# A change to a kernel

A Trainium2 kernel in Tile. Each change is traced through the code before it is run; then its result is given, and at the end why.

## The inputs

From the reference program:

~~~python
D_MODEL = 2048
BATCH = 1
SEQ = 256
DEPTH = 1
CHUNK = 64
Q_BLOCK = 128
ROPE_THETA = 500000.0
EPS = 1e-6
NEG_INF = -1e30
N_BRANCHES = 2
MLA_HEADS = 8
MLA_NOPE = 128
MLA_ROPE = 64
MLA_V = 128
MLA_Q_RANK = 512
MLA_KV_RANK = 256
DSA_HEADS = 8
DSA_KV_HEADS = 2
DSA_GROUP = DSA_HEADS // DSA_KV_HEADS
DSA_HEAD_DIM = 128
DSA_ROT = DSA_HEAD_DIM // 4
IDX_HEADS = 16
IDX_DIM = 64
IDX_ROT = IDX_DIM // 4
DSA_TOPK_MAX = 256
PEER_HEADS = 8
PEER_N_KEYS = 128
PEER_N_EXPERTS = PEER_N_KEYS * PEER_N_KEYS
PEER_KEY_DIM = 128
PEER_TOPK = 16
PEER_TOKEN_BLOCK = 128
IN_SIZES = (
    MLA_Q_RANK,
    MLA_KV_RANK,
    MLA_ROPE,
    DSA_HEADS * DSA_HEAD_DIM,
    DSA_KV_HEADS * DSA_HEAD_DIM,
    DSA_KV_HEADS * DSA_HEAD_DIM,
    IDX_HEADS * IDX_DIM,
    IDX_DIM,
    IDX_HEADS,
    N_BRANCHES * D_MODEL,
)
IN_WIDTH = sum(IN_SIZES)
D_MIX = D_MODEL
MLSTM_WIDTH = D_MIX // 2
MLSTM_HEADS = 4
MLSTM_HEAD_DIM = MLSTM_WIDTH // MLSTM_HEADS
MLSTM_CHUNK = 128
CONV_WIDTH = 4
def setup_inputs(seed=0):
    out = dict(first_inputs(seed))
    for name, value in second_inputs(seed + 1).items():
        if name != "x":
            out[name + "_2"] = value
    return out
def setup_inputs(seed=0):
    import zlib
    import numpy as np
    out = dict(_drawn_inputs(seed))
    spreads = {}
    factors = {}
    for name, (base, spread) in spreads.items():
        noise = np.random.default_rng([zlib.crc32(name.encode()), seed]).standard_normal(out[name].shape)
        drawn = base * np.exp(spread * noise) if base else spread * noise
        out[name] = __import__('jax').numpy.asarray(drawn.astype(out[name].dtype))
    for name, factor in factors.items():
        out[name] = (out[name] * factor).astype(out[name].dtype)
    return out
~~~

## The kernel

This version passes the check below. Parts that the changes do not touch are left out, as marked.

~~~python
from contextlib import ExitStack
import numpy as np
import concourse.bass as bass
import concourse.tile as tile
from concourse import mybir
dt = mybir.dt
F32, F32R, F16, U32, I32 = dt.float32, dt.float32r, dt.float16, dt.uint32, dt.int32
AF = mybir.ActivationFunctionType
OP = mybir.AluOpType
AX = mybir.AxisListType
P = 128
T = 256
TB = 2
D = 2048
KD = D // P
EPS = 1e-6
LOW = -3.0e38
SOON = 800
POOL2 = 0
AW0 = 0
AW2 = 0
class Ctx:
    def __init__(self, ctx, tc):
        self.tc, self.nc = tc, tc.nc
        nc = self.nc
        pool = lambda name, bufs, **kw: ctx.enter_context(tc.tile_pool(name=name, bufs=bufs, **kw))
        self.const = pool("const", 1)
        self.state = pool("state", 1)
        self.wp = pool("weights", 2)
        self.ps = pool("psum", 2, space=bass.MemoryType.PSUM)
        it = self.const.tile([P, P], F32, name="iota_f")
# ... lines 32 to 34 left out
        self.ident = self.const.tile([P, P], F32, name="ident")
        nc.vector.tensor_scalar(self.ident, it, 0.0, None, op0=OP.is_equal)
        self.iota = self.const.tile([P, P], F16, name="iota_h")
        nc.gpsimd.iota(self.iota, pattern=[[1, P]], base=0, channel_multiplier=0,
                       allow_small_or_imprecise_dtypes=True)
        self.half_pi = self.const.tile([P, 1], F32, name="half_pi")
        nc.vector.memset(self.half_pi, float(np.pi / 2))
        self.x = self.state.tile([P, TB, D], F32, name="x")
        self.sq = self.state.tile([P, TB, 4], F32, name="x_sq")
        self.sq2 = self.state.tile([P, TB, 4], F32, name="x_sq2")
        self.twice, self.first, self.normed, self.done, self.fused = False, {}, {}, set(), {}
        self.bg = []
        self.late = []
        self.credit = 0.0
# ... lines 49 to 52 left out
    def defer(self, fn):
        self.late.append(fn)
    def flush(self):
        late, self.late = self.late, []
        for fn in late:
            fn()
    def load_x(self, src, tb):
        for c in range(4):
            cc = slice(c * 512, (c + 1) * 512)
            self.nc.sync.dma_start(self.x[:, tb, cc], src[tb * P:(tb + 1) * P, cc])
            self.square(self.x[:, tb, cc], self.sq[:, tb, c:c + 1])
    def square(self, src, dst):
        junk = self.ps.tile([P, 512], F32, name="ps_u", bufs=2)
        self.nc.scalar.activation(junk, src, AF.Square, accum_out=dst)
    def add_x(self, tb, c, ps, last=True):
        xx = self.x[:, tb, c * 512:(c + 1) * 512]
        self.nc.vector.tensor_tensor(xx, xx, ps, op=OP.add)
        if last:
            self.square(xx, self.sq[:, tb, c:c + 1])
    def sum_sq(self, tb, sq):
        ss = self.wp.tile([P, 1], F32, name="ss", bufs=4)
        self.nc.vector.tensor_reduce(ss, sq[:, tb], AX.X, OP.add)
        return ss
    def gain(self, g, pool, tag, bufs):
        gb = pool.tile([P, D], F32, name="gain", tag=tag, bufs=bufs)
        self.nc.gpsimd.dma_start(gb, bass.AP(tensor=g.tensor, offset=g.offset, ap=[[0, P], [1, D]]))
        return gb
    def normed_cols(self, tb, c):
        if tb not in self.normed:
            self.normed[tb] = self.wp.tile([P, D], F32, name="normed", tag="big", bufs=2)
        return self.normed[tb][:, c * 512:(c + 1) * 512]
    def ahead(self, eng, tb, c, gb, src=None):
        cc = slice(c * 512, (c + 1) * 512)
        eng.tensor_tensor(self.normed_cols(tb, c), self.x[:, tb, cc] if src is None else src, gb[:, cc], op=OP.mult)
        self.done.add((tb, c))
    def norm_begin(self, tb):
        v = self.nc.vector
        ss = self.sum_sq(tb, self.sq)
        if self.twice:
            s2 = self.sum_sq(tb, self.sq2)
            e = self.wp.tile([P, 1], F32, name="rs_e", bufs=2)
            v.tensor_scalar(e, ss, EPS / D, EPS * EPS, op0=OP.mult, op1=OP.add)
            rs = self.rsqrt(s2, 1.0 / D, e)
            self.first[tb] = ss
        else:
            rs = self.rsqrt(ss, 1.0 / D)
        for c in range(4):
            cc = slice(c * 512, (c + 1) * 512)
# ... lines 101 to 110 left out
    def step(self, n):
        self.credit = min(self.credit, 0.0) + n
        idle = 0
        while self.credit > 0 and idle < len(self.bg):
            lane = self.bg.pop(0)
            try:
                took = next(lane)
            except StopIteration:
                continue
            self.bg.append(lane)
            self.credit -= took
            idle = 0 if took else idle + 1
    def lane(self):
        chain = []
        def run():
            while True:
                while not chain:
                    yield 0
                x = chain.pop(0)
                if x is None:
                    return
                yield from x
        self.bg.append(run())
        return chain
    def drain(self):
        while self.bg:
            self.credit = 0.0
            self.step(1)
    def behind(self, ins):
        return self.tc.issue_after(getattr(ins, "ins", ins)) if ins is not None else ExitStack()
    def weights(self, src, n=D, pool=0):
        with self.behind(self.last if self.fine > 0 else None):
            if self.ahead_w:
                with self.tc.high_priority(self.ahead_w):
                    return self.weights_now(src, n, pool)
            return self.weights_now(src, n, pool)
    def weights_now(self, src, n, pool):
        nc = self.nc
        hi = self.wp.tile([P, D], F32R, name="w_hi", bufs=2)
        lo = self.wp.tile([P, D], F32R, name="w_lo", bufs=2)
# ... lines 151 to 153 left out
        for a, b in cuts:
            raw = self.wp.tile([P, D // 2], F32, name="w_raw", bufs=4)
            nc.sync.dma_start(raw[:, :b - a], src[:, a:b])
            raws.append(raw)
        for (a, b), raw in zip(cuts, raws):
            nc.scalar.copy(hi[:, a:b], raw[:, :b - a])
# ... lines 160 to 169 left out
    def products(self, items, left, half=None):
        def mm(out, w, h, start, stop):
            a, b = (w, h) if left else (h, w)
            self.nc.tensor.matmul(out, lhsT=a, rhs=b, start=start, stop=stop)
        for i, (out, w, h, start, stop) in enumerate(items):
            mm(out, w[0], h[0], start, False)
            mm(out, w[0], h[1], False, False)
            if half and 4 * i >= 3 * len(items):
                half()
                half = None
        for out, w, h, start, stop in items:
            mm(out, w[1], h[0], False, stop)
    def row_products(self, ps, wh, wl, hh, hl, ks, n, tbs=range(TB), first=0, last=KD - 1, half=None):
        cut = lambda p, j: p[:, j * n:(j + 1) * n]
        tt = lambda tb: slice(tb * P, (tb + 1) * P)
        self.products([(ps[tb], (cut(wh, j), cut(wl, j)), (hh[:, k, tt(tb)], hl[:, k, tt(tb)]), k == first, k == last)
                       for j, k in enumerate(ks) for tb in tbs], False, half)
    def lead_products(self, ps, tiles, hh, hl, kg, n):
        for tb in range(TB):
            for i, (wh, wl) in enumerate(tiles):
                self.row_products(ps, wh, wl, hh, hl, range(i * kg, (i + 1) * kg), n, (tb,))
    def lead_cols(self, src, hh, hl, dst):
        tiles = [self.weights(src[i], pool=1024) for i in range(2)]
        ps = [self.ps.tile([P, T], F32, name="ps_u", bufs=2) for _ in range(TB)]
        self.lead_products(ps, tiles, hh, hl, 8, T)
        pt = self.ps.tile([P, 2, T], F32, name="ps_g", bufs=2)
        for tb in range(TB):
            r = self.wp.tile([P, T], F32, name="lead", tag="two_a", bufs=2)
            self.nc.scalar.copy(r, ps[tb])
            for i in range(2):
                self.nc.tensor.transpose(pt[:, i, tb * P:(tb + 1) * P], r[:, i * P:(i + 1) * P], self.ident)
        for i in range(2):
            dst(i, pt[:, i])
    def split(self, hi, lo, src):
        self.nc.scalar.copy(hi, src)
        self.nc.vector.tensor_tensor(lo, src, hi.bitcast(F32), op=OP.subtract)
    def rstd(self, src, n, name):
        nc = self.nc
        junk = self.ps.tile([P, 512], F32, name="ps_u", bufs=2)
        ss = self.wp.tile([P, 1], F32, name=name, tag="rs", bufs=2)
        nc.scalar.activation(junk[:, :n], src, AF.Square, accum_out=ss)
        return self.rsqrt(ss, 1.0 / n)
    def rsqrt(self, ss, scale, eps=EPS):
        v = self.nc.vector
        m, q, r = (self.wp.tile([P, 1], F32, name=nm, bufs=3) for nm in ("rs_m", "rs_q", "rs_r"))
        v.tensor_scalar(m, ss, scale, eps, op0=OP.mult, op1=OP.add)
        v.tensor_scalar(q.bitcast(I32), m.bitcast(I32), 1, None, op0=OP.logical_shift_right)
        v.tensor_scalar(r.bitcast(I32), q.bitcast(I32), -1.0, float(0x5f3759df), op0=OP.mult, op1=OP.add)
        v.tensor_scalar(m, m, -0.5, None, op0=OP.mult)
        for _ in range(3):
            v.scalar_tensor_tensor(q, r, m, r, op0=OP.mult, op1=OP.mult)
            self.last = v.scalar_tensor_tensor(r, q, 1.5, r, op0=OP.add, op1=OP.mult)
        return r
    def hT(self):
        return (self.state.tile([P, KD, T], F32R, name="hT_hi"),
                self.state.tile([P, KD, T], F32R, name="hT_lo"))
    def norm_T(self):
        with self.tc.high_priority(SOON):
            hh, hl = self.hT()
            for tb in range(TB):
                n = self.normed.pop(tb)
                tt = slice(tb * P, (tb + 1) * P)
                for c in range(4):
                    ps = self.ps.tile([P, 4, P], F32, name="ps_v", bufs=4)
# ... lines 234 to 237 left out
        if self.twice:
            def scale():
                for tb in range(TB):
                    r = self.rsqrt(self.first[tb], 1.0 / D)
                    for c in range(4):
                        o = self.x[:, tb, c * 512:(c + 1) * 512]
                        self.nc.vector.tensor_scalar(o, o, r, None, op0=OP.mult)
                        yield 0.4
            self.bg.append(scale())
            self.twice = False
        return hh, hl
SEL = 16
QP = 768
UP = 768
UN = 14
S0 = 2.8
G0 = 6
NH = 8
HK = NH * SEL
GS = 2.0 ** 15
def peer(K, wq, keys, u, v, g_out, g_next=None, dst=None, later=None):
# ... lines 259 to 261 left out
    rp = ctx.enter_context(K.tc.tile_pool(name="route", bufs=1))
    kt = rp.tile([P, keys.shape[1], P], F32, name="keysT", tag="acts", bufs=4)
    nc.gpsimd.dma_start(kt, keys)
    hh, hl = K.norm_T()
    i1T = rp.tile([P, T], F32, name="i1T")
    i2T = rp.tile([P, T], F16, name="i2T")
    gh = rp.tile([P, T], F16, name="g_hi")
    gl = rp.tile([P, T], F16, name="g_lo")
    iota16 = rp.tile([P, SEL], F32, name="iota16")
    nc.vector.tensor_copy(iota16, K.iota[:, :SEL])
    vals = rp.tile([P, TB, 2 * NH, SEL], F32, name="vals")
    idx = rp.tile([P, TB, 2 * NH, SEL], U32, name="idx")
    def top16(vals, idx, s):
        nc.vector.max(vals[:, 0:8], s)
        nc.vector.max_index(idx[:, 0:8], vals[:, 0:8], s)
        nc.vector.match_replace(s, vals[:, 0:8], s, LOW)
        nc.vector.max(vals[:, 8:16], s)
        nc.vector.max_index(idx[:, 8:16], vals[:, 8:16], s)
    def first_tops(S, hp):
        for tb in range(TB):
            top16(vals[:, tb, hp], idx[:, tb, hp], S[:, tb])
            yield 1.0
    def cols(ps, w):
        K.products([(ps, [p[:, k * P:(k + 1) * P] for p in w], (hh[:, k], hl[:, k]), k == 0, k == KD - 1)
                    for k in range(KD)], True)
    chain = K.lane()
    def scores(q, qt):
        halves = 2 if split_heads else 1
        sp = [K.ps.tile([P, TB, P], F32, name="ps_g", bufs=2) for _ in range(halves)]
# ... lines 291 to 298 left out
        for h in range(halves):
            S = rp.tile([P, TB, P], F32, name="scores", bufs=2)
            nc.scalar.copy(S, sp[h])
            chain.append(first_tops(S, halves * q + h))
    def query(q, ps):
        qt = rp.tile([P, T], F32, name="qT", bufs=2)
        nc.scalar.copy(qt, ps)
        scores(q, qt)
    K.lead_cols(wq, hh, hl, query)
    K.step(3.0 if split_heads else 2.0)
    for q in range(2, nq):
        w = K.weights(wq[q], pool=QP)
        ps = K.ps.tile([P, T], F32, name="ps_u", bufs=2)
# ... lines 312 to 315 left out
    RECTS = ((0, 1, 16), (1, 3, 8), (4, 4, 4), (8, 8, 2))
    NC = sum(n * m for _, n, m in RECTS)
    def routing(tb):
# ... lines 319 to 323 left out
        cand = K.wp.tile([P, NH, NC], F32, name="cand", tag="big", bufs=2)
        o = 0
        for a0, n, m in RECTS:
            B = [P, NH, n, m]
# ... lines 328 to 332 left out
        tv = rp.tile([P, NH, SEL], F32, name="tv")
        ti = rp.tile([P, NH, SEL], U32, name="ti")
# ... lines 335 to 337 left out
        new = lambda name, d=F32: rp.tile([P, NH, SEL], d, name=name)
# ... lines 339 to 358 left out
        sm = rp.tile([P, NH], F32, name="sm")
        v.tensor_reduce(sm, dif, AX.X, OP.add)
        v.reciprocal(sm, sm)
        G = dif
# ... lines 363 to 365 left out
        for half, pf in enumerate((p_, m1)):
            oh = K.wp.tile([P, NH, SEL, SEL], F32, name="oh", tag="big", bufs=2)
# ... lines 368 to 371 left out
            nc.gpsimd.tensor_tensor(oh, oh, i4[:, :, half, None, :].to_broadcast([P, NH, SEL, SEL]), op=OP.mult)
            sel.append(oh)
        yield 1.5
        idx2 = rp.tile([P, 2, HK], F32, name="idx2")
# ... lines 376 to 378 left out
        ps = K.ps.tile([P, 4, P], F32, name="ps_g", bufs=2)
# ... lines 380 to 389 left out
    NJ = 64
    TG = 8
    st = {}
    def gates(r, on_pool):
        def prepare(t0):
            oh1 = K.wp.tile([P, TG, P], F16, name="oh1", tag="two_a", bufs=2)
# ... lines 396 to 398 left out
            oh2 = rp.tile([P, TG, NJ], F16, name="oh2", bufs=2)
# ... lines 400 to 402 left out
            rh = rp.tile([P, TG, NJ], F16, name="rh", bufs=2)
            rl = rp.tile([P, TG, NJ], F16, name="rl", bufs=2)
# ... lines 405 to 407 left out
        def use(t0, oh1, rh, rl):
            ps = K.ps.tile([P, TG, NJ], F32, name="ps_g", bufs=2)
# ... lines 410 to 438 left out
    for r in range(2):
        st.update(done=0, groups=0, A=[rp.tile([P, 16, T], F32, name="acts", tag="acts", bufs=4) for _ in range(4)])
        K.bg.append(gates(r, 8 if r else G0))
        for jp in range(NJ // 2):
            if r == 0 and st["groups"] == T // TG and later is not None:
                K.bg.append(later)
                later = None
            ps = K.ps.tile([P, 2, T], F32, name="ps_u", bufs=2)
# ... lines 447 to 454 left out
            if tg:
                tmp = K.wp.tile([P, 2, T], F32, name="act_tmp", tag="two_b", bufs=2)
# ... lines 457 to 464 left out
        if later is not None:
            K.bg.append(later)
            later = None
        end = r == 1
        ext = {}
        for dh in range(2):
            acc = [[K.ps.tile([P, 512], F32, name="ps_v", bufs=4) for _ in range(2)] for _ in range(TB)]
            def tile_v(jp):
                wh, wl = K.weights(v[dh, r * NJ // 2 + jp])
                a = st["A"][jp // 8][:, (2 * jp) % 16:(2 * jp) % 16 + 2]
                ch = K.wp.tile([P, 2, T], F32R, name="coef_hi", tag="two_a", bufs=2)
                cl = K.wp.tile([P, 2, T], F32R, name="coef_lo", tag="two_b", bufs=2)
                K.split(ch, cl, a)
                def mm(tbs, cs):
                    at = lambda jj, c: slice(jj * 1024 + c * 512, jj * 1024 + (c + 1) * 512)
                    tt = lambda tb: slice(tb * P, (tb + 1) * P)
                    K.products([(acc[tb][c], (wh[:, at(jj, c)], wl[:, at(jj, c)]), (ch[:, jj, tt(tb)], cl[:, jj, tt(tb)]),
                                 jp == 0 and jj == 0, jp == NJ // 2 - 1 and jj == 1)
                                for jj in range(2) for tb in tbs for c in cs], False)
                return mm
            def add(tb, c):
                C = 2 * dh + c
                K.add_x(tb, C, acc[tb][c], end)
                if end and dh and dst is None:
                    cc = slice(C * 512, (C + 1) * 512)
                    o, z = K.x[:, tb, cc], ext["z"][:, tb, c * 512:(c + 1) * 512]
                    nc.vector.tensor_tensor(z, o, ext["g"][:, cc], op=OP.mult)
                    K.square(z, K.sq2[:, tb, C:C + 1])
                    K.ahead(nc.vector if c else nc.gpsimd, tb, C, ext["g2"], z)
                    nc.gpsimd.tensor_tensor(o, o, ext["g"][:, cc], op=OP.mult)
            def first_half():
                ext["g"] = K.gain(g_out, rp, "acts", 4)
                if dst is None:
                    ext["g2"] = K.gain(g_next, rp, "acts", 4)
                    ext["z"] = rp.tile([P, TB, 1024], F32, name="gained", tag="acts", bufs=4)
# ... lines 500 to 539 left out
OS = 6
NEG = -1.0e30
TWO_PI_SCALES = (2.0 ** 22, 2.0 ** 11, 1.0)
ROUND = 1.5 * 2.0 ** 23
def two_pi_parts(scale, n=4):
# ... lines 545 to 547 left out
    for _ in range(n):
# ... lines 549 to 553 left out
        p = Fraction(int(rest * Fraction(2) ** -e)) * Fraction(2) ** e
        parts.append(float(p))
        rest -= p
    return parts
def reduce_angle(K, r, n, scales=TWO_PI_SCALES):
    nc = K.nc
    for s in scales:
        nc.vector.tensor_scalar(n, r, 1.0 / (2.0 * np.pi * s), ROUND, op0=OP.mult, op1=OP.add)
        nc.vector.tensor_scalar(n, n, ROUND, None, op0=OP.subtract)
        for c in two_pi_parts(s):
            nc.vector.scalar_tensor_tensor(r, n, -c, r, op0=OP.mult, op1=OP.add)
        yield 2
    nc.vector.tensor_scalar(r, r, 3.1415925, -3.1415925, op0=OP.min, op1=OP.max)
def mix1(K, I):
    nc, tc, ctx = K.nc, K.tc, ExitStack()
    mp = ctx.enter_context(tc.tile_pool(name="mix1", bufs=1))
    wt = lambda shape, name, bufs=2, dtype=F32, tag=None: mp.tile(shape, dtype, name=name, tag=tag or name, bufs=bufs)
    b8 = lambda shape, name, dtype=F32: mp.tile(shape, dtype, name=name, tag="b8", bufs=5)
    ps_g = lambda shape: K.ps.tile(shape, F32, name="ps_g", bufs=2)
    ps_u = lambda shape: K.ps.tile(shape, F32, name="ps_u", bufs=2)
    ps_v = lambda shape: K.ps.tile(shape, F32, name="ps_v", bufs=4)
# ... lines 575 to 583 left out
    K.fine = 2
    tiles = []
    for tb in range(TB):
        K.load_x(I["x"], tb)
        if tb == 0:
            for c in range(4):
# ... lines 590 to 597 left out
                nc.scalar.copy(gb[:, cc], ps)
        tiles.append(K.weights(I["in_cq"][tb], pool=1024))
    for c in range(4):
        K.ahead(nc.gpsimd, 1, c, gb)
# ... lines 602 to 607 left out
    NF = 33
    inv = wt([NF, 1], "inv", 1)
    nc.gpsimd.dma_start(inv, I["rope_inv"])
    posi = K.wp.tile([NF, T], I32, name="posi", tag="two_a", bufs=2)
    pap = I["positions"]
    nc.gpsimd.dma_start(posi, bass.AP(tensor=pap.tensor, offset=pap.offset, ap=[[0, NF], [1, T]]))
    gq = K.wp.tile([P, 512], F32, name="gq", tag="two_b", bufs=2)
    nc.gpsimd.dma_start(gq, bass.AP(tensor=I["mla_q_norm_g"].tensor, offset=I["mla_q_norm_g"].offset, ap=[[0, P], [1, 512]]))
    gkv = K.wp.tile([P, 256], F32, name="gkv", tag="two_b", bufs=2)
    nc.gpsimd.dma_start(gkv, bass.AP(tensor=I["mla_kv_norm_g"].tensor, offset=I["mla_kv_norm_g"].offset, ap=[[0, P], [1, 256]]))
    fsel = K.wp.tile([NF, 3, P], F32, name="rope_sel", tag="big", bufs=2)
# ... lines 619 to 621 left out
    def tables():
        buf = K.wp.tile([NF, 4, T], F32, name="angles", tag="big", bufs=2)
# ... lines 624 to 638 left out
    def rows(src, n, kg, step=2):
        ps = [(ps_g if tiles else ps_v)([P, 512]) for _ in range(TB)]
        if tiles:
            K.lead_products([p[:, :n] for p in ps], tiles, hh, hl, kg, n)
        for i in range(len(tiles), KD // kg):
            wh, wl = K.weights(src[i], kg * n)
            K.row_products([p[:, :n] for p in ps], wh, wl, hh, hl, range(i * kg, (i + 1) * kg), n)
            if i == 1:
                K.flush()
            K.step(step)
        tiles.clear()
        return ps
    def cols(out, w, off, nk, bh, bl):
        K.products([(out, [p[:, off + k * P:off + (k + 1) * P] for p in w], (bh[:, k], bl[:, k]), k == 0, k == nk - 1)
                    for k in range(nk)], True)
    def norm_rows(ps, n, g, dst):
        nk = n // P
        nms = []
        for tb in range(TB):
            r = K.rstd(ps[tb][:, :n], n, "rs")
            nm = K.wp.tile([P, 512], F32, name="normed", tag="two_a", bufs=2)[:, :n]
            nc.vector.scalar_tensor_tensor(nm, ps[tb][:, :n], r, g, op0=OP.mult, op1=OP.mult)
            nms.append(nm)
        def rest():
            for tb, nm in enumerate(nms):
                pt = ps_g([P, 4, P])
                for i in range(nk):
                    nc.tensor.transpose(pt[:, i], nm[:, i * P:(i + 1) * P], K.ident)
                K.split(dst[:, 0, :, tb * P:(tb + 1) * P], dst[:, 1, :, tb * P:(tb + 1) * P], pt[:, :nk])
        K.defer(rest)
    def rope(dst, ps, kind, then=None):
        raw = K.wp.tile([P, T], F32, name="rope_raw", tag="two_a", bufs=2)
        nc.scalar.copy(raw, ps)
        def rest():
            pp = ps_g([P, T])
            nc.tensor.matmul(pp, lhsT=perm[:, kind], rhs=raw, start=True, stop=True)
            m = wt([P, T], "rope_m", 3, tag="one")
            nc.vector.tensor_tensor(m, pp, sinF[:, kind], op=OP.mult)
            nc.gpsimd.tensor_tensor(raw, raw, cosF[:, kind], op=OP.mult)
            nc.vector.tensor_tensor(dst, raw, m, op=OP.add)
            if then:
                then()
        K.defer(rest)
    K.bg.append(tables())
    cqT = b8([P, 2, 4, T], "cqT", F32R)
    ckvT = wt([P, 2, 2, T], "ckvT", 1, F32R, tag="four")
# ... lines 685 to 700 left out
    def in_t(i):
        w = K.weights(I["in_t"][i])
        ps = ps_u([P, T])
        cols(ps, w, 0, KD, hh, hl)
        K.flush()
        return ps
    def pads(dst, ps, kind):
        tmp = K.wp.tile([P, T], F32, name="pad_tmp", tag="two_a", bufs=2)
        def then():
            nc.scalar.copy(dst[0:64, 0], tmp[0:64])
            nc.scalar.copy(dst[64:P, 1], tmp[64:P])
        rope(tmp, ps, kind, then)
    pads(kpe, in_t(0), 0)
    qn = b8([P, 8, T], "q_nope")
    qp = K.wp.tile([P, 4, T], F32, name="q_pe", tag="big", bufs=2)
# ... lines 716 to 741 left out
    def attention(dst, scores, V, scale, bias):
        for hp in range(4):
            pT = wt([P, 2, TB, T], "probsT", 1, tag="four")
            for tb in range(TB):
                n = (tb + 1) * P
                S = ps_v([P, 2, T])
# ... lines 748 to 750 left out
                e = K.wp.tile([P, 2, T], F32, name="probs", tag="two_b", bufs=2)
# ... lines 752 to 785 left out
    def mla_scores(S, h, tb, n):
        tt = slice(tb * P, (tb + 1) * P)
        nc.tensor.matmul(S, lhsT=qn[:, h, tt], rhs=kn[:, h, :n], start=True, stop=False)
        nc.tensor.matmul(S, lhsT=qp[:, h // 2, tt], rhs=kpe[:, h % 2, :n], start=False, stop=True)
    oa = b8([P, 8, T], "o_mla")
    chain = K.lane()
    chain.append(attention(oa, mla_scores, lambda h, kb: va[:, kb, h * P:(h + 1) * P],
                          (128 + 64) ** -0.5, None))
    pads(kix, in_t(1), 2)
    K.step(2)
    iq = K.wp.tile([P, 8, T], F32, name="iq", tag="big", bufs=2)
# ... lines 797 to 825 left out
    K.flush()
    chain.append(indexer())
    dq = b8([P, 8, T], "dq")
    for i in range(8):
        rope(dq[:, i], in_t(12 + i), 1)
        K.step(3)
    def dsa_scores(S, h, tb, n):
        nc.tensor.matmul(S, lhsT=dq[:, h, tb * P:(tb + 1) * P], rhs=dkT[:, h // 4, :n], start=True, stop=True)
# ... lines 834 to 838 left out
    def gate(i, dst):
        w = K.weights(I["in_gates"][i])
        ps = ps_u([P, T])
        cols(ps, w, 0, KD, hh, hl)
        nc.scalar.activation(dst, ps, AF.Sigmoid)
# ... lines 844 to 848 left out
    for src in (oa, ob):
        hi, lo = b8([P, 8, T], "o_hi", F32R), b8([P, 8, T], "o_lo", F32R)
        K.split(hi, lo, src)
        oT.append((hi, lo))
    for i in range(KD):
        g1 = wt([P, T], "gate1", 3, tag="one")
# ... lines 855 to 868 left out
def out_proj(K, src, hh, hl, gb, order=(0, 1, 2, 3), per=1, ready=None):
    nc = K.nc
    for c0 in range(0, 4, per):
        ps = [[K.ps.tile([P, 512], F32, name="ps_v", bufs=4) for _ in range(TB)] for _ in range(per)]
        def tile_o(c, i):
            wh, wl = K.weights(src[(c0 + c) * 4 + i])
            def mm(*tbs):
                K.row_products(ps[c], wh, wl, hh, hl, range(4 * i, 4 * i + 4), 512, tbs, 4 * order[0], 4 * order[-1] + 3)
                if i == order[-1]:
                    with K.tc.high_priority(SOON if c0 + per == 4 else 0):
                        for tb in tbs:
                            K.add_x(tb, c0 + c, ps[c][tb])
                            K.ahead(nc.vector if c0 + c == 3 else nc.gpsimd, tb, c0 + c, gb)
            return mm
# ... lines 883 to 898 left out
NB = 32
HEADS = 1000
SS = 1.4
SQ = 1.4
CP = 1024
VP = 688
MH = 4
# ... lines 906 to 920 left out
def s5_prepare(K, I, dram):
    nc, v = K.nc, K.nc.vector
    prm = K.wp.tile([P, 64, NB], F32, name="s5_prm", tag="big", bufs=2)
    slot = iter(range(64))
# ... lines 925 to 928 left out
    nc.gpsimd.dma_start(prm[:, 3:35].rearrange("p a b -> p (a b)"), I["s5_b"])
    t, x, th, ar, ai, den, fr, fi, u = (new() for _ in range(9))
    iscr = new().bitcast(I32)
    mag, c, s = (new() for _ in range(3))
# ... lines 933 to 945 left out
    v.tensor_scalar(ar, ar, 1.0, None, op0=OP.subtract)
    v.tensor_tensor(den, lr, lr, op=OP.mult)
    v.tensor_tensor(t, li, li, op=OP.mult)
    v.tensor_tensor(den, den, t, op=OP.add)
    v.reciprocal(den, den)
    yield 3
    v.tensor_tensor(fr, ar, lr, op=OP.mult)
    v.tensor_tensor(t, ai, li, op=OP.mult)
    v.tensor_tensor(fr, fr, t, op=OP.add)
    v.tensor_tensor(fr, fr, den, op=OP.mult)
    v.tensor_tensor(fi, ai, lr, op=OP.mult)
    v.tensor_tensor(t, ar, li, op=OP.mult)
    v.tensor_tensor(fi, fi, t, op=OP.subtract)
    v.tensor_tensor(fi, fi, den, op=OP.mult)
    yield 3
    Z = K.wp.tile([P, 8, 2, 4, 32], F32, name="s5_z", tag="big", bufs=2)
# ... lines 962 to 979 left out
    for i in range(4):
        ii = slice(2 * i, 2 * i + 2)
        ps = K.ps.tile([P, 2, 2, P], F32, name="ps_g", bufs=2)
# ... lines 983 to 1013 left out
    base = K.wp.tile([P, 2, NB, 2, 16], F32, name="s5_base", tag="big", bufs=2)
# ... lines 1015 to 1017 left out
    for k in range(4):
        n = 2 ** k
        B = [P, NB, 2, n]
# ... lines 1021 to 1028 left out
    buf = K.wp.tile([P, 4, 2, T], F32, name="s5_tab", tag="big", bufs=2)
    g = nc.gpsimd
    for b in range(NB):
        tab = buf[:, b % 2]
        tm = buf[:, 2:4].rearrange("p m c (i j) -> p m c i j", i=16)
        B = [P, 2, 16, 16]
# ... lines 1035 to 1041 left out
def s5_dram(K, ctx):
    dp = ctx.enter_context(K.tc.tile_pool(name="s5_dram", bufs=1, space=bass.MemoryType.DRAM))
    return dict(bt=dp.tile([8, 2, 32, 4, T], F32, name="s5_bt"), u=dp.tile([2, 2, P, T], F32, name="s5_u"), mag=dp.tile([P, NB], F32, name="s5_mag"),
                tab=dp.tile([NB, P, 2 * T], F32, name="s5_rot"))
def mix2(K, I, dram):
    nc, tc, ctx = K.nc, K.tc, ExitStack()
    v, act, pe, g = nc.vector, nc.scalar, nc.tensor, nc.gpsimd
    mp = ctx.enter_context(tc.tile_pool(name="mix2", bufs=1))
    wt = lambda shape, name, bufs=1, dtype=F32, tag=None: mp.tile(shape, dtype, name=name, tag=tag or name, bufs=bufs)
    ps_g = lambda shape: K.ps.tile(shape, F32, name="ps_g", bufs=2)
    ps_u = lambda shape: K.ps.tile(shape, F32, name="ps_u", bufs=2)
    ps_v = lambda shape: K.ps.tile(shape, F32, name="ps_v", bufs=4)
    hh, hl = K.norm_T()
    def load(shape, name, src, tag=None):
        t = wt(shape, name, tag=tag) if tag != "big" else K.wp.tile(shape, F32, name=name, tag="big", bufs=2)
        nc.gpsimd.dma_start(t, src)
        return t
    bt = K.wp.tile([P, 2, 4, 2, P], F32, name="bt", tag="big", bufs=2)
# ... lines 1060 to 1068 left out
    v.tensor_scalar(maskT, K.diff, 0.0, NEG, op0=OP.is_lt, op1=OP.mult)
    def in_cols(src):
        w = K.weights(src, pool=CP)
        ps = ps_u([P, T])
        items = [(ps, [p[:, k * P:(k + 1) * P] for p in w], (hh[:, k], hl[:, k]), k == 0, k == KD - 1) for k in range(KD)]
        K.products(items, True, lambda: K.step(SS))
        return ps
    uT = wt([P, 8, T], "uT")
    us = wt([P, 2, 4, T], "u_parts")
    ys = uT
    have = dict(u=0, ys=0)
    X, S, Y, rots = {}, {}, {}, {}
    def s5_parts(i):
        j = i % 2
        uh, ul = wt([P, T], "u_hi", 2, F32R, "s5y"), wt([P, T], "u_lo", 2, tag="s5sg")
        act.copy(uh, uT[:, i])
        g.tensor_tensor(ul, uT[:, i], uh.bitcast(F32), op=OP.subtract)
        for k, u in enumerate((uh.bitcast(F32), ul)):
            nc.sync.dma_start(dram["u"][j, k], u)
            for s in range(2):
                nc.sync.dma_start(us[64 * k + 32 * s:64 * k + 32 * s + 32, j],
                                  dram["u"][j, k].rearrange("(q r) t -> r q t", q=4))
            nc.sync.dma_start(bt[64 * k:64 * k + 64, j], dram["bt"][i].rearrange("s r q (c n) -> (s r) q c n", c=2))
    def s5_in(b):
        i, q = divmod(b, 4)
        if q == 2 and i < 7:
            s5_parts(i + 1)
        tab = wt([P, 2, T], "rot", 3)
        nc.sync.dma_start(tab, dram["tab"][b].rearrange("p (c t) -> p c t", c=2))
        rots[b] = cb, sb = [tab[:, k:k + 1].to_broadcast([P, 2, T]) for k in range(2)]
        px = ps_v([P, 2, T])
        for part in range(2):
            pe.matmul(px[:, part], lhsT=bt[:, i % 2, q, part].bitcast(F32R), rhs=us[:, i % 2, q].bitcast(F32R), start=True, stop=True)
        m1, m2 = wt([P, 2, T], "m1", 2), wt([P, 2, T], "m2", 2)
        v.tensor_tensor(m1, px, cb, op=OP.mult)
        v.tensor_tensor(m2, px, sb, op=OP.mult)
        X[b] = xt = K.wp.tile([P, 2, T], F32, name="s5_xt", tag="two_a", bufs=2)
        v.tensor_tensor(xt[:, 0], m1[:, 0], m2[:, 1], op=OP.add)
        v.tensor_tensor(xt[:, 1], m2[:, 0], m1[:, 1], op=OP.subtract)
    def s5_scan(b):
        xt = X.pop(b)
        cb, sb = rots.pop(b)
        mb = mag[:, b:b + 1].to_broadcast([P, T])
        st = wt([P, 2, T], "m1", 2)
        for part in range(2):
            v.tensor_tensor_scan(st[:, part], mb, xt[:, part], 0.0, op0=OP.mult, op1=OP.add)
        m3 = wt([P, 2, T], "m2", 2)
        m4 = K.wp.tile([P, 2, T], F32, name="s5_m4", tag="two_a", bufs=2)
        g.tensor_tensor(m3, st, cb, op=OP.mult)
        v.tensor_tensor(m4, st, sb, op=OP.mult)
        S[b] = m3, m4
    def s5_out(b):
        i, q = divmod(b, 4)
        rows = slice(32 * q, 32 * q + 32)
        m3, m4 = S.pop(b)
        s = K.wp.tile([P, 2, T], F32, name="s5_s", tag="two_b", bufs=2)
        g.tensor_tensor(s[:, 0], m3[:, 0], m4[:, 1], op=OP.add)
        g.tensor_tensor(s[:, 1], m3[:, 1], m4[:, 0], op=OP.subtract)
        if q == 0:
            Y[i] = ps_v([P, T])
        return lambda: s5_y(b, s)
    def s5_y(b, s):
        i, q = divmod(b, 4)
        rows = slice(32 * q, 32 * q + 32)
        for part in range(2):
            pe.matmul(Y[i][rows], lhsT=ct[:, b, part], rhs=s[:, part], start=part == 0, stop=part == 1,
                      tile_position=(0, 32 * q))
        if q < 3:
            return None
        yy = wt([P, T], "s5y", 2)
        v.scalar_tensor_tensor(yy, uT[:, i], dd[:, i:i + 1], Y.pop(i), op0=OP.mult, op1=OP.add)
        act.activation(yy, yy, AF.Gelu)
        return lambda: s5_glu(i, yy)
    def s5_glu(i, yy):
        ab = ps_g([P, 2, T])
        for part in range(2):
            pe.matmul(ab[:, part], lhsT=glu[:, i, part], rhs=yy, start=True, stop=True)
        sg = wt([P, T], "s5sg", 2)
        act.activation(sg, ab[:, 1], AF.Sigmoid)
        v.tensor_tensor(ys[:, i], sg, ab[:, 0], op=OP.mult)
        have["ys"] = i + 1
    def s5():
        todo = []
        def due(n):
            for f in [f for m, f in todo if m <= n]:
                g = f()
                if g:
                    todo.append((n + 1, g))
            todo[:] = [(m, f) for m, f in todo if m > n]
        for n in range(NB + 2):
            while n < NB and min((n + 2) // 4, 7) >= have["u"]:
                yield 0
            due(n)
            if n < NB:
                s5_in(n)
            if 1 <= n <= NB:
                s5_scan(n - 1)
            if n >= 2:
                todo.append((n + 2, s5_out(n - 2)))
            yield 2.4
        n = NB + 2
        while todo:
            due(n)
            n += 1
            yield 0.5
    K.bg.append(s5())
    K.ahead_w = AW2
    def u_in(i, ps):
        act.copy(uT[:, i], ps)
        if i == 0:
            s5_parts(0)
        have["u"] = i + 1
        K.step(SS)
    K.lead_cols(I["in2_u"], hh, hl, u_in)
    for i in range(2, 8):
        u_in(i, in_cols(I["in2_u"][i]))
    va = wt([P, TB, MH, 257], "v_aug")
    v.memset(va[:, :, :, 256:257], 1.0)
    gate = wt([P, TB, 8], "gate")
    sel = wt([4, MH, P], "sel")
    v.tensor_copy(sel, K.ident[0:4, 0:4, None].to_broadcast([4, MH, P]))
    R = {}
    for c in range(3):
        ps = [ps_u([P, 512]) for _ in range(TB)]
        for i in range(4):
            wh, wl = K.weights(I["in2_v"][c * 4 + i], 4 * 344, pool=VP)
            K.row_products([p[:, :344] for p in ps], wh, wl, hh, hl, range(4 * i, 4 * i + 4), 344, half=lambda: K.step(SS))
            K.step(SS)
        for tb in range(TB):
            a = c * 344
            while a < min((c + 1) * 344, 1024):
                h, o = divmod(a, 256)
                n = min(256 - o, (c + 1) * 344 - a)
                act.copy(va[:, tb, h, o:o + n], ps[tb][:, a - c * 344:a - c * 344 + n])
                a += n
            if c == 2:
                v.tensor_tensor(gate[:, tb], ps[tb][:, 336:344], bgt, op=OP.add)
    def gates():
        row = lambda name: wt([4, T], name)
        li, x, e, t, b, m = (row("row_" + n) for n in ("li", "x", "e", "t", "b", "m"))
        it = wt([4, T], "row_i", dtype=I32)
        ps = ps_g([4, 2, T])
        for tb in range(TB):
            for k in range(2):
                pe.transpose(ps[:, k, tb * P:(tb + 1) * P], gate[:, tb, 4 * k:4 * k + 4], K.ident)
        act.copy(li, ps[:, 0])
        act.copy(x, ps[:, 1])
        v.scalar_tensor_tensor(e, x, -1.0, x, op0=OP.mult, op1=OP.max)
        v.tensor_scalar(e, e, -1.0, None, op0=OP.mult)
        exp_exact(K, e, e, t, it)
        yield 3
        v.tensor_scalar(t, e, 2.0, None, op0=OP.add)
        v.reciprocal(t, t)
        v.tensor_tensor(e, e, t, op=OP.mult)
        v.tensor_tensor(b, e, e, op=OP.mult)
        v.tensor_scalar(t, b, 1.0 / 15, None, op0=OP.mult)
        for k in (13, 11, 9, 7, 5, 3):
            v.scalar_tensor_tensor(t, t, 1.0 / k, b, op0=OP.add, op1=OP.mult)
        v.scalar_tensor_tensor(t, t, 1.0, e, op0=OP.add, op1=OP.mult)
        yield 3
        v.tensor_scalar(x, x, 0.0, None, op0=OP.min)
        v.scalar_tensor_tensor(x, t, -2.0, x, op0=OP.mult, op1=OP.add)
        one = wt([4, 1], "one")
        v.memset(one, 1.0)
        for c in range(TB):
            cc = slice(c * P, (c + 1) * P)
            v.tensor_tensor_scan(e[:, cc], one.to_broadcast([4, P]), x[:, cc], 0.0, op0=OP.mult, op1=OP.add)
        v.tensor_tensor(b, li, e, op=OP.subtract)
        yield 2
        m0 = wt([4, 1], "m0")
        v.tensor_tensor_scan(m[:, 0:P], b[:, 0:P], b[:, 0:P], 0.0, op0=OP.max, op1=OP.max)
        v.tensor_tensor(m0, e[:, P - 1:P], m[:, P - 1:P], op=OP.add)
        v.tensor_tensor_scan(m[:, P:T], b[:, P:T], b[:, P:T], m0, op0=OP.max, op1=OP.max)
        v.tensor_tensor(e, e, m, op=OP.add)
        v.tensor_scalar(e, e, -1.0, None, op0=OP.mult)
        v.tensor_scalar(x, m, -1.0, None, op0=OP.mult)
        sint = wt([4, P], "sint")
        act.activation(sint, x[:, P:T], AF.Exp, bias=m0)
        wl = wt([4, P], "wl")
        act.activation(wl, b[:, 0:P], AF.Exp, bias=x[:, P - 1:P])
        yield 2
        pc = ps_g([P, 8, 4])
        for tb in range(TB):
            pe.transpose(pc[:, tb], b[:, tb * P:(tb + 1) * P], K.ident[0:4, 0:4])
            pe.transpose(pc[:, 2 + tb], e[:, tb * P:(tb + 1) * P], K.ident[0:4, 0:4])
        pe.transpose(pc[:, 4], wl, K.ident[0:4, 0:4])
        col = wt([P, 5, 4], "col")
        act.copy(col[:, 0:2], pc[:, 0:2])
        act.activation(col[:, 2:4], pc[:, 2:4], AF.Exp)
        act.copy(col[:, 4], pc[:, 4])
        R.update(nm=x, sint=sint, col=col)
        yield 1
    K.bg.append(gates())
    qT, kT = wt([P, 8, T], "qT"), wt([P, 8, T], "kT")
    so = wt([P, 8, T], "so")
    def conv(dst, ps, i):
        y = wt([P, T], "conv_y", 2, tag="s5y")
        act.activation(y, ps, AF.Copy, scale=cw[:, i, 3:4])
        for j in range(3):
            n = 3 - j
            v.scalar_tensor_tensor(y[:, n:], ps[:, :T - n], cw[:, i, j:j + 1], y[:, n:], op0=OP.mult, op1=OP.add)
        act.activation(dst, y, AF.Silu)
    def head(h):
        col = R["col"]
        pk = ps_g([P, 2, P])
        for i in range(2):
            pe.transpose(pk[:, i], kT[:, 2 * h + i, 0:P], K.ident)
        kw = wt([P, 2, P], "kw", 2, tag="s5sg")
        v.tensor_scalar(kw, pk, col[:, 4, h:h + 1], None, op0=OP.mult)
        nb = ps_g([P, T + P])
        pe.matmul(nb[:, 0:T], lhsT=sel[:, h], rhs=R["nm"], start=True, stop=True)
        pe.matmul(nb[:, T:T + P], lhsT=sel[:, h], rhs=R["sint"], start=True, stop=True)
        qs = wt([P, 2, P], "qs", 2, tag="m1")
        v.scalar_tensor_tensor(qs, qT[:, 2 * h:2 * h + 2, P:T], 1.0 / 16,
                               nb[:, None, T:T + P].to_broadcast([P, 2, P]), op0=OP.mult, op1=OP.mult)
        W = wt([P, 2, P], "W", 2, tag="m2")
        v.tensor_tensor(W, nb[:, 0:T].rearrange("p (c t) -> p c t", c=2), maskT[:, None, :].to_broadcast([P, 2, P]), op=OP.add)
        yield 2
        for c in range(2):
            act.activation(W[:, c], W[:, c], AF.Exp, bias=col[:, c, h:h + 1])
        C0 = wt([P, 2, 257], "C0", 3, tag="rot")
        for i in range(2):
            pc = ps_g([P, 257])
            pe.matmul(pc, lhsT=kw[:, i], rhs=va[:, 0, h], start=True, stop=True)
            act.copy(C0[:, i], pc)
        st = ps_g([P, 2, P])
        for c in range(2):
            cc = slice(c * P, (c + 1) * P)
            for i in range(2):
                pe.matmul(st[:, c], lhsT=kT[:, 2 * h + i, cc], rhs=qT[:, 2 * h + i, cc], start=i == 0, stop=i == 1)
        v.scalar_tensor_tensor(W, st, 1.0 / 16, W, op0=OP.mult, op1=OP.mult)
        yield 2
        raw = K.wp.tile([P, 2, T], F32, name="ml_num", tag="two_b", bufs=2)
        dens, sss = [], []
        for c in range(2):
            num = ps_g([P, 257])
            pe.matmul(num, lhsT=W[:, c], rhs=va[:, c, h], start=True, stop=c == 0)
            if c == 1:
                for i in range(2):
                    pe.matmul(num, lhsT=qs[:, i], rhs=C0[:, i], start=False, stop=i == 1)
            den = wt([P, 1], "den", 2)
            v.tensor_scalar(den, num[:, 256:257], -1.0, None, op0=OP.mult)
            v.tensor_tensor(den, den, num[:, 256:257], op=OP.max)
            act.copy(raw[:, c], num[:, 0:256])
            v.tensor_tensor(den, den, col[:, 2 + c, h:h + 1], op=OP.max)
            v.reciprocal(den, den)
            dens.append(den)
        hns = []
        for c, den in enumerate(dens):
            hn = wt([P, T], "hn", 2, tag="s5sg")
            ss = wt([P, 1], "ss", 2)
            act.activation(hn, raw[:, c], AF.Square, scale=den, accum_out=ss)
            hns.append(hn)
            sss.append(ss)
        yield 2
        for c, (den, hn, ss) in enumerate(zip(dens, hns, sss)):
            r = K.rsqrt(ss, 1.0 / 256)
            v.tensor_tensor(den, den, r, op=OP.mult)
            act.activation(hn, raw[:, c], AF.Copy, scale=den)
        yield 2
        for c, hn in enumerate(hns):
            pt = ps_g([P, 2, P])
            for i in range(2):
                pe.transpose(pt[:, i], hn[:, i * P:(i + 1) * P], K.ident)
            for i in range(2):
                o = so[:, 2 * h + i, c * P:(c + 1) * P]
                v.scalar_tensor_tensor(o, pt[:, i], ng[:, 2 * h + i:2 * h + i + 1], o, op0=OP.mult, op1=OP.mult)
        yield 2
    ready = dict(h=0)
    def heads():
        for h in range(MH):
            while ready["h"] <= h:
                yield 0
            steps = head(h)
            while True:
                with tc.high_priority(HEADS):
                    took = next(steps, None)
                if took is None:
                    break
                yield took
    K.bg.append(heads())
    for i in range(8):
        act.activation(so[:, i], in_cols(I["in2_o"][i]), AF.Sigmoid)
        K.step(SQ)
    for h in range(MH):
        for i in range(4):
            dst = (qT if i < 2 else kT)[:, 2 * h + i % 2]
            conv(dst, in_cols(I["in2_qk"][4 * h + i]), 4 * h + i)
            K.step(SQ)
        ready["h"] = h + 1
    ch, cl = K.hT()
    def before(i):
        while i >= 2 and have["ys"] < 4 * (i - 1):
            K.credit = 0.0
            K.step(1)
        src, k = (ys, 8) if i >= 2 else (so, 0)
        K.split(ch[:, 4 * i:4 * i + 4], cl[:, 4 * i:4 * i + 4], src[:, 4 * i - k:4 * i - k + 4])
    K.drain()
    K.ahead_w = AW0
    out_proj(K, I["w_out_2"], ch, cl, K.gain(I["norm2_g"], mp, "qT", 1), (2, 3, 0, 1), 2, before)
    ctx.close()
def _ws(w):
    d, c = w.shape
    return np.ascontiguousarray(w.reshape(d // 128, 128, c // 128, 128).transpose(2, 1, 0, 3)).reshape(c // 128, 128, d)
def _rows(w, kg):
    d, n = w.shape
    return np.ascontiguousarray(w.reshape(d // (128 * kg), kg, 128, n).transpose(0, 2, 1, 3)).reshape(-1, 128, kg * n)
def _chunks(w, n, kg):
    return np.concatenate([_rows(w[:, i:i + n], kg) for i in range(0, w.shape[1], n)])
def _lead(w):
    o = _ws(w)
    o[:2] = _rows(w[:, :256], 8)
    return o
def rope_constants():
    inv = np.zeros((33, 1), np.float32)
    inv[:32, 0] = 500000.0 ** (-(np.arange(32) * 2.0) / 64)
    perm = np.zeros((128, 3, 128), np.float32)
    sel = np.zeros((33, 3, 128), np.float32)
    for kind, (block, rot) in enumerate(((64, 64), (128, 32), (64, 16))):
        half = rot // 2
        for p in range(128):
            i = p % block
            if i >= rot:
                sel[32, kind, p] = 1.0
                continue
            sel[(i % half) * (32 // half), kind, p] = 1.0
            if i < half:
                perm[p + half, kind, p] = -1.0
            else:
                perm[p - half, kind, p] = 1.0
    return perm, inv, sel
def layout1(a):
    o = {}
    w = np.asarray(a["w_in"])[0]
    cut = lambda s, n: w[:, s:s + n]
    o["in_cq"] = _rows(cut(0, 512), 4)
    o["in_kv"] = _rows(np.concatenate([cut(512, 256), cut(3456, 16)], 1), 4)
    o["in_dv"] = _rows(cut(2112, 256), 8)
    o["in_t"] = _ws(np.concatenate([cut(768, 64), cut(768, 64), cut(3392, 64), cut(3392, 64), cut(2368, 1024),
                                    cut(1856, 256), cut(832, 1024)], 1))
    o["in_gates"] = _ws(cut(3472, 4096))
    uq = np.asarray(a["mla_w_uq"])[0]
    uq = np.concatenate([uq[:, :, :128].reshape(512, 1024), uq[:, :, 128:].reshape(512, 512)], 1)
    o["uq"] = np.ascontiguousarray(_ws(uq).reshape(3, 4, 128, 512).transpose(0, 2, 1, 3)).reshape(3, 128, 2048)
    uk = np.asarray(a["mla_w_uk"])[0].reshape(256, 1024)
    o["uk"] = np.ascontiguousarray(_ws(uk).transpose(1, 0, 2)).reshape(128, 2048)
    o["uv"] = _rows(np.asarray(a["mla_w_uv"])[0].reshape(256, 1024), 2)[0]
    wa, wb = _ws(np.asarray(a["w_branch_a"])[0]), _ws(np.asarray(a["w_branch_b"])[0])
    o["w_ab"] = np.concatenate([wa, wb], 2)
    o["w_out"] = _chunks(np.asarray(a["w_out"])[0], 512, 4)
    for n in ("mla_q_norm_g", "mla_kv_norm_g"):
        o[n] = np.ascontiguousarray(np.asarray(a[n])[0])
    o["positions"] = np.ascontiguousarray(np.asarray(a["positions"]))
    o["rope_perm"], o["rope_inv"], o["rope_sel"] = rope_constants()
    return o
def layout2(a):
    o = {}
    get = lambda n: np.asarray(a[n])[0]
    w = get("w_in_2")
    q, k, v, og, gt, u = (w[:, s:e] for s, e in ((0, 1024), (1024, 2048), (2048, 3072), (3072, 4096), (4096, 4104), (4104, 5128)))
    o["in2_u"] = _lead(u)
    o["in2_v"] = _chunks(np.concatenate([v, gt], 1), 344, 4)
    o["in2_o"] = _ws(og)
    order = lambda x, y: np.concatenate([c for h in range(4) for c in (x[:, 256 * h:256 * h + 256], y[:, 256 * h:256 * h + 256])], 1)
    o["in2_qk"] = _ws(order(q, k))
    cw = get("conv_qk_w_2")
    o["conv_w"] = np.ascontiguousarray(order(cw[:, :1024], cw[:, 1024:]).reshape(4, 16, 128).transpose(2, 1, 0))
    o["b_gates"] = np.ascontiguousarray(get("b_gates_2"))
    o["mlstm_norm_g"] = np.ascontiguousarray(get("mlstm_norm_g_2").reshape(8, 128).T)
    st = lambda x: x.reshape(32, 128).T
    o["s5_lam"] = np.ascontiguousarray(np.stack([st(get("s5_lambda_re_2")), st(get("s5_lambda_im_2")),
                                                 st(np.repeat(get("s5_log_dt_2")[:, None], 64, 1))], 1))
    sb = lambda x: x.reshape(32, 128, 16).transpose(1, 0, 2).reshape(128, 512)
    o["s5_b"] = np.ascontiguousarray(np.concatenate([sb(get("s5_b_re_2")), sb(get("s5_b_im_2"))], 1))
    c = np.zeros((2, 64, 32, 2, 2, 16), np.float32)
    for part, n in enumerate(("s5_c_re_2", "s5_c_im_2")):
        x = get(n).reshape(32, 2, 16, 64)
        for g in range(2):
            c[g, :, :, part, g, :] = x[:, g].transpose(2, 0, 1)
    o["s5_c"] = c.reshape(128, 32, 2, 32)
    o["s5_d"] = np.ascontiguousarray(get("s5_d_2").reshape(8, 128).T)
    x = get("s5_glu_w_2").reshape(8, 8, 16, 2, 16)
    gl = np.zeros((8, 16, 8, 2, 8, 16), np.float32)
    for g in range(8):
        gl[g, :, :, :, g, :] = x[:, g].transpose(1, 0, 2, 3)
    o["s5_glu"] = gl.reshape(128, 8, 2, 128)
    o["w_out_2"] = _chunks(get("w_out_2"), 512, 4)
    return o
def layout_peer(wq, keys, u, v):
    wq = np.asarray(wq)[0].reshape(2048, -1)
    k = np.asarray(keys)[0]
    if k.ndim == 4:
        k = np.ascontiguousarray(k.transpose(1, 3, 0, 2)).reshape(128, 8, 128)
    else:
        k = np.ascontiguousarray(k.transpose(2, 0, 1))
    u = np.ascontiguousarray(np.asarray(u)[0].reshape(128, 128, 16, 128).transpose(1, 3, 2, 0)).reshape(128, 128, 2048)
    v = np.ascontiguousarray(np.asarray(v)[0].reshape(128, 64, 2, 2, 1024).transpose(3, 1, 0, 2, 4)).reshape(2, 64, 128, 2048)
    return _lead(wq), k, u, v
def layout(a):
    o = layout1(a)
    o.update(layout2(a))
    o["x"] = np.ascontiguousarray(np.asarray(a["x"])[0])
    o["p1_q"], o["p1_k"], o["p1_u"], o["p1_v"] = layout_peer(a["peer_w_q"], a["peer_sub_keys"], a["peer_u"], a["peer_v"])
    o["p2_q"], o["p2_k"], o["p2_u"], o["p2_v"] = layout_peer(a["peer_wq_2"], a["peer_subkeys_2"], a["peer_u_2"], a["peer_v_2"])
    for n, m in (("norm_mix_g", "norm_mix_g"), ("norm_ffn_g", "norm_ffn_g"), ("norm1_g", "norm1_g_2"), ("norm2_g", "norm2_g_2")):
        o[n] = np.ascontiguousarray(np.asarray(a[m])[0])
    o["norm_mix_g"] = np.ascontiguousarray(o["norm_mix_g"].reshape(16, 128).T)
    o["norm_mix_row"] = np.ascontiguousarray(np.asarray(a["norm_mix_g"]).reshape(1, 2048))
    o["norm_final_g"] = np.ascontiguousarray(np.asarray(a["norm_final_g"]))
    o["final_g"] = np.ascontiguousarray(np.asarray(a["final_g_2"]))
    return o
def program(tc, I, out):
    with ExitStack() as ctx:
        K = Ctx(ctx, tc)
        dram = s5_dram(K, ctx)
        mix1(K, I)
        peer(K, I["p1_q"], I["p1_k"], I["p1_u"], I["p1_v"], I["norm_final_g"], g_next=I["norm1_g"],
             later=s5_prepare(K, I, dram))
        mix2(K, I, dram)
        peer(K, I["p2_q"], I["p2_k"], I["p2_u"], I["p2_v"], I["final_g"], dst=out)
def kernel(**inputs):
    import concourse.bacc as bacc
    from concourse.bass_utils import run_bass_kernel_spmd
    arrays = layout(inputs)
    nc = bacc.Bacc("TRN2", target_bir_lowering=False, num_devices=1)
    I = {n: nc.dram_tensor("in_" + n, a.shape, dt.from_np(a.dtype), kind="ExternalInput").ap() for n, a in arrays.items()}
    out = nc.dram_tensor("out", (T, D), F32, kind="ExternalOutput").ap()
    with tile.TileContext(nc, schedule_with_timeline_sim=True) as tc:
        program(tc, I, out)
    r = run_bass_kernel_spmd(nc, [{"in_" + n: a for n, a in arrays.items()}], core_ids=[0])
    return r.results[0]["out"].reshape(1, T, D)
~~~

## The check

Each version is built for the chip and then run in the instruction-level simulator with its race detector on. The run must end, and the outputs must be finite and agree with the reference within bounds. A version can fail by a data race, a semaphore race, a deadlock, NaN or inf, wrong values, a read of memory that it has not written, or a refusal by the build. The simulator fills memory that was never written with NaN and refuses most reads of bytes that still belong to an earlier tile. Tile gives a tile its slot at its first write; tiles of one tag take their slots in the order in which the code first writes them, while other ready work may be reordered; a deadlock over slots is found when the kernel is built. The race detector takes semaphore waits and drains, with what follows from them, as order. Queue order serves between TensorE's matmuls and transposes, except in the row-tile case below; on another engine it does not order a compute instruction's write after an earlier compute instruction's read, whatever the distance. It also counts as data races, when nothing orders them, two engines on one PSUM bank and 32-partition quadrant, reads included; two matmuls from different row tiles of one tiling mode into one bank and quadrant; and two Pool instructions in which different Q7 cores both read or both write the same 16 partitions, the cores being counted from each operand's start partition. A wait on an engine's compute instruction covers its earlier compute instructions. Most reads of SBUF or PSUM bytes last written under another tensor's name are refused, padding included.

## Change 1, to the kernel above

~~~diff
--- before.py
+++ after.py
@@ -1273,7 +1273,7 @@
         pk = ps_g([P, 2, P])
         for i in range(2):
             pe.transpose(pk[:, i], kT[:, 2 * h + i, 0:P], K.ident)
-        kw = wt([P, 2, P], "kw", 2, tag="s5sg")
+        kw = K.wp.tile([P, 2, P], F32, name="kw", tag="two_a", bufs=2)
         v.tensor_scalar(kw, pk, col[:, 4, h:h + 1], None, op0=OP.mult)
         nb = ps_g([P, T + P])
         pe.matmul(nb[:, 0:T], lhsT=sel[:, h], rhs=R["nm"], start=True, stop=True)
@@ -1306,7 +1306,7 @@
             if c == 1:
                 for i in range(2):
                     pe.matmul(num, lhsT=qs[:, i], rhs=C0[:, i], start=False, stop=i == 1)
-            den = wt([P, 1], "den", 2)
+            den = wt([P, 1], "den", 4)
             v.tensor_scalar(den, num[:, 256:257], -1.0, None, op0=OP.mult)
             v.tensor_tensor(den, den, num[:, 256:257], op=OP.max)
             act.copy(raw[:, c], num[:, 0:256])
@@ -1316,7 +1316,7 @@
         hns = []
         for c, den in enumerate(dens):
             hn = wt([P, T], "hn", 2, tag="s5sg")
-            ss = wt([P, 1], "ss", 2)
+            ss = wt([P, 1], "ss", 4)
             act.activation(hn, raw[:, c], AF.Square, scale=den, accum_out=ss)
             hns.append(hn)
             sss.append(ss)
@@ -1335,8 +1335,8 @@
                 v.scalar_tensor_tensor(o, pt[:, i], ng[:, 2 * h + i:2 * h + i + 1], o, op0=OP.mult, op1=OP.mult)
         yield 2
     ready = dict(h=0)
-    def heads():
-        for h in range(MH):
+    def heads(first):
+        for h in range(first, MH, 2):
             while ready["h"] <= h:
                 yield 0
             steps = head(h)
@@ -1346,7 +1346,7 @@
                 if took is None:
                     break
                 yield took
-    K.bg.append(heads())
+    K.bg += [heads(0), heads(1)]
     for i in range(8):
         act.activation(so[:, i], in_cols(I["in2_o"][i]), AF.Sigmoid)
         K.step(SQ)
~~~

### Trace

1. Diff in order.
 - `kw` moves from mix2 tag `s5sg` (2 slots) to weights tag `two_a` (2 slots, shared with `s5_xt`, `s5_m4`).
 - `den` goes from 2 to 4 slots.
 - `ss` goes from 2 to 4 slots.
 - `heads(first)` walks `range(first, MH, 2)`.
 - Two lanes are appended: heads 0, 2 and heads 1, 3.

2. `kw` stays [128, 2, 128] F32, 1 KiB, inside the 2 KiB of `s5_xt`. `v.tensor_scalar(kw, pk, ...)` writes all of it before `pe.matmul(pc, lhsT=kw[:, i], ...)`. It has one PSUM tensor input and is legal on the vector engine. Four extra [P, 1] tiles are a small growth; the total cannot be formed from the printed lines.

3. Name the parts of `head` between yields 1 to 5. `kw` lives over parts 1-2, `qs` (`m1`) and `W` (`m2`) over 1-3, `C0` (`rot`, 3 slots) over 2-3, `raw` (`two_b`) and `den`, `ss` over 3-4, `hn` (`s5sg`) over 3-5. Two heads need at most 4 `den` and 4 `ss`, which the new counts hold.

4. Which parts overlap? `step` conserves credit while a lane has work. Assume the `scale` lane (8 × 0.4) and an otherwise empty `bg`; the end of peer is left out. The u phase gives 14 × 1.4 = 19.6 and the v phase 33.6, so about 21 S5 trips at 2.4. The o phase gives 22.4, shared with gates (11), reaching about 26. Head 0's q/k columns give 11.2, reaching about 31 of 34 trips. Then `ready["h"]` is 1.

5. The next 11.2 run roughly as A1, trip 31, A2, trip 32, A3 (A is head 0). Then `ready["h"]` is 2: B1, trip 33, A4, B2, tail, A5. Next: B3, C1, B4, C2, B5. In `drain`: C3, D1, C4, D2, C5, D3 onward. The lanes run about two parts apart.

6. Could two heads and S5 lock up over `rot`? If A2 and B2 both preceded A3 with two tabs live, C0 of B would wait while its two `pc` tiles held both `ps_g` slots, and A's `num` would queue behind them. The count in step 5 puts B1 after A3, and `if n < NB: s5_in(n)` makes no tab after trip 31. By B2, `s5_scan(31)` has been traced, so tab 31 drains and C0 has room. The pattern is not reached.

7. Can `kw` of head 0 lock `two_a`? First-write order is xt(30), m4(29), kwA, xt(31), m4(30).
 - kwA needs m4(29) gone. `s5_out(29)`, traced in trip 31, reads it and needs only a `two_b` slot, freed by `s5_y(27)`; neither uses kwA.
 - xt(31) then takes kwA's slot after the `pc` matmuls, which need only `ps_g`: pk is freed by kwA, nb by qs and W.
 - m1(31) takes st(29)'s slot; xt(31) releases it to st(30), which frees xt(30) for m4(30).
 - `m2`: WA takes m2(30)'s slot, m2(31) takes m3(29)'s, and m3(30) follows m2(31).
 No cycle. kwB comes after m4(31), with m4(30) freed by `s5_out(30)`, and no further xt exists.

8. `two_b`: s(29), s(30), rawA, s(31). rawA waits for `s5_y(29)`, traced in trip 33, which needs s(29) and Y(7) only. Closed.

9. `s5sg`: both hn of a head are written in one part, so heads cannot split the pair. hnB waits for A5's transposes. `pt` follows B's earlier `ps_g` tiles, each drained without hn: `num` goes to `raw` and `den`. The last `sg` comes between hnB and hnC or near them; `ab` then holds one `ps_g` slot while `pt` can turn over in the other. That order ends too.

10. Is `R["col"]` set before head 0? Gates runs through `R.update(...)` during the first q/k columns by step 4's count, ahead of A1. Head 1 reads `qT`, `kT` only after `ready["h"] = h + 1` reaches 2.

11. Ordering and values: heads touch disjoint `so` slices, `K.drain()` finishes both lanes before `out_proj`, and the shared `rsqrt` tiles are consumed inside one part. `den` is overwritten only by its own head. Heads add no Pool instruction. Two live PSUM tiles never share a bank under the slot allocation, and the PSUM page's bank × quadrant rule is met by Tile's semaphores, between two engines within a tile and on the tile reuse.

12. Weighing: the riskiest new access is `kw` in `two_a` beside `s5_xt` and `s5_m4`; `g.tensor_tensor(s[:, 0], m3[:, 0], m4[:, 1], op=OP.add)` and its partner free the slot without needing `kw`. A slot deadlock remains the leading alternative if the left-out lines shift the credit. A pass is forecast.

Verdict before the run: it passes the check (chance of passing: 80 in 100).

### Result

The version passed the check.

## Why change 1 passed

A near version deadlocked:

~~~text
DeadlockException: Deadlock detected!
Tile gain_27112 (needed by I-27113, InstDMACopy from kernel.py::78) is waiting for a slot of tag 'qT' of pool 'mix2' (bufs=1); all of that tag's slots are held by qT_24800.
Tile kw_26324 (needed by I-26325, InstTensorScalarPtr from kernel.py::1277) is waiting for a slot of tag 's5sg' of pool 'mix2' (bufs=2); all of that tag's slots are held by hn_26250, hn_26253.
Tile w_hi_27260 (needed by I-27266, InstTensorCopy from kernel.py::159) is waiting for a slot of tag 'w_hi' (without tag= or offset=, a tile's tag is its name) of pool 'weights' (bufs=2); all of that tag's slots are held by w_hi_27190, w_hi_27224.
[cut]
~~~

From that version to this one:

~~~diff
--- before.py
+++ after.py
@@ -1274,5 +1274,5 @@
         for i in range(2):
             pe.transpose(pk[:, i], kT[:, 2 * h + i, 0:P], K.ident)
-        kw = wt([P, 2, P], "kw", 2, tag="s5sg")
+        kw = K.wp.tile([P, 2, P], F32, name="kw", tag="two_a", bufs=2)
         v.tensor_scalar(kw, pk, col[:, 4, h:h + 1], None, op0=OP.mult)
         nb = ps_g([P, T + P])
@@ -1307,5 +1307,5 @@
                 for i in range(2):
                     pe.matmul(num, lhsT=qs[:, i], rhs=C0[:, i], start=False, stop=i == 1)
-            den = wt([P, 1], "den", 2)
+            den = wt([P, 1], "den", 4)
             v.tensor_scalar(den, num[:, 256:257], -1.0, None, op0=OP.mult)
             v.tensor_tensor(den, den, num[:, 256:257], op=OP.max)
@@ -1317,5 +1317,5 @@
         for c, den in enumerate(dens):
             hn = wt([P, T], "hn", 2, tag="s5sg")
-            ss = wt([P, 1], "ss", 2)
+            ss = wt([P, 1], "ss", 4)
             act.activation(hn, raw[:, c], AF.Square, scale=den, accum_out=ss)
             hns.append(hn)
~~~

The easiest place to break was the start of head 1 while head 0 still held both `hn` tiles. Head 0 first writes them in its third part and holds them until the transposes of its fifth. By the credit count, head 1's first part falls between.

In the near version `kw` shared tag `s5sg`, which has 2 slots. The message shows it: `kw_26324` waits, slots held by `hn_26250, hn_26253`. The message does not print the rest of the cycle. The likely rest is in `ps_g`, also 2 slots. `pk` stays live until `kw` is written. Head 1's `pc` needs `lhsT=kw[:, i]` and is written before head 0's later `pt`. That `pt` must be written, by the transposes that read `hn`, before `hn` is released. The waits for `gain_27112` and `w_hi_27260` are likely downstream.

The line that keeps this version right is `kw = K.wp.tile([P, 2, P], F32, name="kw", tag="two_a", bufs=2)`. The `two_a` tiles just ahead of head 1's `kw` are `s5_xt`, `s5_m4` and head 0's `kw`, whose releases do not need head 1's `kw`. The deciding rule, that tiles of one tag are first written in code order, comes from the check's text. Tile found the near version's deadlock while building, so nothing reached a chip.

The trace in hindsight. Steps 5, 7 and 9 decided it together. Step 5 puts B1 and B2 between A3 and A5, the order that matches the message. Step 7 shows `two_a` turning over without head 1's `kw`. Step 9 shows head 1's `hn` waiting only on transposes written earlier. Step 9 reaches a true conclusion, but its example `num` is wrong: by step 5's order, head 1's `ps_g` tiles ahead of head 0's `pt` are `pk`, `nb`, `pc` and `st`, which also drain without `hn`.

The counts recompute: 14 × 1.4 = 19.6, 24 × 1.4 = 33.6, 16 × 1.4 = 22.4, gates 11, five parts per head. Step 4 assumed what `bg` holds, resting on left-out lines, and step 9's "or near them" is a loose placement of the last `sg`. The result settles the doubt over shifted credit for this build. The trace never said that the old `s5sg` placement closes a cycle.

To carry over. When one sequential lane is split into two interleaved lanes, check each tag that holds both an early tile and a late tile of the same body: the second lane's early tile can wait on the first lane's late ones while a second shared tag closes the cycle.
